# A change to a kernel

A Trainium2 kernel in raw Bass. Each change is traced through the code before it is run; then its result is given, and at the end why.

## The inputs

From the reference program:

~~~python
D_MODEL = 1024
BATCH = 1
SEQ = 256
DEPTH = 2
N_EVEN = (DEPTH + 1) // 2
N_ODD = DEPTH // 2
HEAD_DIM = 64
CONV_W = 3
A_W = D_MODEL // 2
B_W = D_MODEL - A_W
POOL_WINDOWS = (2, 4, 8, 16)
N_POOL = len(POOL_WINDOWS)
POOL_G = B_W // N_POOL
EV_IN_W = 3 * A_W + B_W
MIX_W = A_W + B_W
H_FOX = D_MODEL // (2 * HEAD_DIM)
H_MOBA = D_MODEL // (2 * HEAD_DIM)
H_ATT = H_FOX + H_MOBA
ATT_W = H_ATT * HEAD_DIM
OD_IN_W = 3 * ATT_W + H_FOX
ATTN_SCALE = HEAD_DIM ** -0.5
FOX_Q_BLOCK = 128
MOBA_BLOCK = 256
MOBA_TOPK = 3
MOBA_Q_CHUNK = 32
T5_BUCKETS = 32
T5_MAX_DIST = 128
FORGET_BIAS_INIT = 2.0
D_FF = 2816
RMS_EPS = 1e-6
GRID_W = 64
CTX_LEN = 256
N_MIXERS = 2
N_A = (DEPTH + 1) // 2
N_B = DEPTH // 2
MLA_HEADS = 8
QK_NOPE = 128
QK_ROPE = 64
V_DIM = 128
QK_DIM = QK_NOPE + QK_ROPE
Q_LORA = 384
KV_LORA = 256
ROPE_THETA = 10000.0
Q_BLOCK = 128
GM_CHUNK = 128
GM_GROUPS = 8
GM_HALF = 2 * D_MODEL
GM_GROUP_DIM = GM_HALF // GM_GROUPS
FFN_HIDDEN = 4 * D_MODEL
N_MOD = 6
def setup_inputs(seed=0):
    out = dict(first_inputs(seed))
    for name, value in second_inputs(seed + 1).items():
        if name != "x":
            out[name + "_2"] = value
    return out
def setup_inputs(seed=0):
    import zlib
    import numpy as np
    out = dict(_drawn_inputs(seed))
    spreads = {}
    factors = {'ffn_conv_b': 7.127,
     'ctx_2': 3.587,
     'norm_mix_g_2': 3.264,
     'mla_q_a_norm_2': 8.0,
     'mla_kv_a_norm_2': 8.0,
     'mla_q_norm_2': 8.0,
     'mla_k_norm_2': 8.0,
     'gm_ln_g_2': 5.544,
     'gm_ln_b_2': 24.295,
     'gm_bs_2': 5.722,
     'norm_ffn_g_2': 4.521}
    for name, (base, spread) in spreads.items():
        noise = np.random.default_rng([zlib.crc32(name.encode()), seed]).standard_normal(out[name].shape)
        drawn = base * np.exp(spread * noise) if base else spread * noise
        out[name] = jnp.asarray(drawn.astype(out[name].dtype))
    for name, factor in factors.items():
        out[name] = (out[name] * factor).astype(out[name].dtype)
    return out
~~~

## The kernel

This version passes the check below. Parts that the changes do not touch are left out, as marked.

~~~python
from contextlib import ExitStack
import concourse.bass as bass
from concourse import mybir
F32 = mybir.dt.float32
F32R = mybir.dt.float32r
ALU = mybir.AluOpType
ACT = mybir.ActivationFunctionType
AX = mybir.AxisListType
P = 128
S = 256
TT = S // P
D = 1024
# ... lines 13 to 23 left out
MH = 8
NOPE, ROPE, VD = 128, 64, 128
QKD = NOPE + ROPE
QL, KVL = 384, 256
CTX = 256
KT = (CTX + S) // P
# ... lines 30 to 57 left out
def build(nc, I, out):
    ctx = ExitStack()
    with ctx:
# ... lines 61 to 71 left out
        acc = sb("acc", [P, 5, 1024])
# ... lines 73 to 78 left out
        pe_g = sb("pe_g", [P, 2, ROPE])
# ... lines 80 to 86 left out
        ps = [ctx.enter_context(nc.psum_tensor(f"ps{i}", [P, 512], F32)) for i in range(8)]
# ... lines 88 to 146 left out
        R_STEPS = HID // 256
# ... lines 148 to 176 left out
        T_HEAD = len(width)
# ... lines 178 to 182 left out
        T_WO = len(width)
        for j in range(4):
            add(t_src(I["mla_wo_2"][0], 2), 2, D, j)
        T_RELU0 = add_paired(*relu_sources(0), R_STEPS)
# ... lines 187 to 201 left out
        U_BC1 = U_FFN1 + 32
# ... lines 203 to 207 left out
        hi_done, lo_done, w_used = sem("hi_done"), sem("lo_done"), sem("w_used")
        side_full = [sem(f"side_full{i}") for i in range(SLOTS)]
        side_used = sem("side_used")
# ... lines 211 to 217 left out
        acc_zero, ada_ps, mod_ready = sem("acc_zero"), sem("ada_ps"), sem("mod_ready")
# ... lines 219 to 229 left out
        LA = group("la", "kv_sb", "q_sb", "ksq", "qsq", "psq", "krstd", "qrstd", "kscaled", "qscaled", "lt_ps", "lxf", "lhi", "l_ready", "a_ps", "a_sq",
                   "head_q", "values", "a_rstd", "kn", "qpe", "kq_ps", "kq", "s_ps", "max", "exp", "rec", "p", "t_ps", "pt_a", "pt_d",
                   "o_ps", "ohi", "a_ready")
# ... lines 233 to 244 left out
        def _(sp):
            sp.dma_start(h[:, :, :], I["x"][0].rearrange("(t p) d -> p t d", p=P)).then_inc(in_h, 16)
            def load(t):
                if t >= SLOTS:
                    sp.wait_ge(lo_done, t - SLOTS + 1)
                at, parts = 0, straight[t]
# ... lines 251 to 254 left out
            def load_gated(layer, base):
# ... lines 256 to 259 left out
                with sp.Fori(0, LOOP1 - LOOP0) as i:
# ... lines 261 to 263 left out
                    for m, (src, k, n) in enumerate(views):
                        s = (first + m) % SLOTS
                        sp.wait_ge(lo_done, free[m])
# ... lines 267 to 270 left out
            def load_paired(f, w, base, steps, loop0, loop1):
# ... lines 272 to 274 left out
                with sp.Fori(0, (loop1 - loop0) // 2) as i:
# ... lines 276 to 280 left out
                    for m, (src, k, n) in enumerate(views):
                        s = (first + m) % SLOTS
                        sp.wait_ge(lo_done, free[m])
# ... lines 284 to 309 left out
            for t in range(T_LA, T_RELU0):
                load(t)
            load_paired(*relu_sources(0), T_RELU0, R_STEPS, 2, 14)
# ... lines 313 to 328 left out
        def _(act):
# ... lines 330 to 390 left out
            for m in range(2):
                t = T_EV + 2 + 3 * m
                act.wait_ge(w_used, t + 1)
                nc.scalar.activation(ev_c, ps[(2 + 3 * m) % 4][:, :], ACT.Copy).then_inc(EV["gate"], 1)
# ... lines 395 to 492 left out
            kva = wk(6144, KT * (KVL + ROPE)).rearrange("p (t d) -> p t d", t=KT)
            cq = wk(2048, TT * QL).rearrange("p (t d) -> p t d", t=TT)
            act.wait_ge(LA["a_ps"], 1)
            for t in range(TT):
                nc.scalar.activation(kva[:, t, :], ps[t][:, 0:KVL + ROPE], ACT.Copy).then_inc(LA["kv_sb"], 1)
            norm("lat", h, lambda b: mod[:, 24 + b:25 + b], lambda b: mod[:, 16 + b:17 + b], late=T_LA + 3)
            def kv_squares(t):
                act.wait_ge(LA["kv_sb"], t + 1)
                nc.scalar.activation(wk(KVL * t, KVL), kva[:, t, 0:KVL], ACT.Square, accum_out=st[:, 48 + t:49 + t])\
                    .then_inc(LA["ksq"], 1)
            def rotary_squares(t):
                nc.scalar.activation(wk(KT * KVL + TT * QL + ROPE * t, ROPE), kva[:, t, KVL:], ACT.Square,
# ... lines 505 to 509 left out
            for t in range(TT):
                nc.scalar.activation(kva[:, TT + t, :], ps[6 + t][:, 0:KVL + ROPE], ACT.Copy).then_inc(LA["kv_sb"], 1)
            for t in range(TT, KT):
# ... lines 513 to 518 left out
            for t in range(TT):
                act.wait_ge(LA["q_sb"], t + 1)
                nc.scalar.activation(wk(KT * KVL + QL * t, QL), cq[:, t, :], ACT.Square, accum_out=st[:, 52 + t:53 + t])\
                    .then_inc(LA["qsq"], 1)
            for t in range(TT, KT):
# ... lines 524 to 526 left out
            for b in range(2):
                nc.scalar.activation(lf_kv[:, 512 * b:512 * b + 512], ps[6 + b][:, :], ACT.Copy, scale=col("mla_kv_a_norm_2", b))\
                    .then_inc(LA["lxf"], 1)
            act.wait_ge(LA["lt_ps"], 2)
            for b in range(3):
                nc.scalar.activation(lf_q[:, S * b:S * b + S], ps[5 - b // 2][:, S * (b % 2):S * (b % 2) + S], ACT.Copy,
                                     scale=col("mla_q_a_norm_2", b)).then_inc(LA["lxf"], 1)
# ... lines 534 to 538 left out
            la_v = [v.rearrange("p (t d) -> p t d", t=KT) for v in (wk(3072, 512), wk(3584, 512), acc[:, 2, 512:1024])]
            la_p = wk(4096, 1024).rearrange("p (t k) -> p t k", t=TT)
            la_pt = wk(5120, 1024)
            la_junk = acc[:, 1, :]
            def la_values(i):
                act.wait_ge(LA["head_q"], i + 1)
                for t in range(TT):
                    nc.scalar.activation(la_junk[:, KT * NOPE + QKD * t:KT * NOPE + QKD * t + QKD], ps[2][:, QKD * t:QKD * t + QKD], ACT.Square,
                                         accum_out=st[:, 76 + t:77 + t]).then_inc(LA["a_sq"], 1)
                act.wait_ge(w_used, T_HEAD + i + 1)
                for t in range(KT):
# ... lines 550 to 555 left out
                split(T_HEAD + i + 4)
            def la_transposed(i):
# ... lines 558 to 560 left out
                nc.scalar.activation(la_ktb[p][0:ROPE, :], ps[0][0:ROPE, :], ACT.Copy)
                nc.scalar.activation(la_qt[p][:, 0:S], ps[1][:, 0:S], ACT.Copy, scale=col("mla_q_norm_2"))
                nc.scalar.activation(la_qt[p][0:ROPE, S:2 * S], ps[1][0:ROPE, S:2 * S], ACT.Copy).then_inc(LA["kq"], 1)
            la_values(0)
            la_transposed(0)
            for i in range(MH + 1):
# ... lines 567 to 569 left out
                if i + 1 < MH:
                    la_values(i + 1)
                if i < MH:
# ... lines 573 to 579 left out
                if i + 1 < MH:
                    la_transposed(i + 1)
            for j in range(3):
                split(T_WO + j + 4)
# ... lines 584 to 602 left out
            norm("relu0", h, lambda b: mod[:, 40 + b:41 + b], lambda b: mod[:, 32 + b:33 + b], late=T_RELU0 + 3)
            relu(0, T_RELU0)
# ... lines 605 to 614 left out
            for t in range(TT):
                act.wait_ge(GM["mu"], 1)
                for c in range(4):
                    junk = ps[4 + c][:, :] if t else acc[:, 3 + c // 2, 512 * (c % 2):512 * (c % 2) + 512]
# ... lines 619 to 624 left out
            gm_t = [acc[:, 4, 512 * m:512 * m + 512] for m in range(2)]
# ... lines 626 to 652 left out
        onehot = acc[0:33, 4, 0:511]
        bias_rows = acc[0:8, 4, 512:1023]
        t5_bias = acc[:, 0:3, :].rearrange("p a b -> p (a b)").rearrange("p (h k) -> p h k", h=8)
        flip = acc[:, 3, 512:640]
# ... lines 657 to 662 left out
        at_l = acc[:, 4, 0:512].rearrange("p (b t q) -> p b t q", b=2, t=TT)
        kva = wk(6144, KT * (KVL + ROPE)).rearrange("p (t d) -> p t d", t=KT)
# ... lines 665 to 669 left out
        la_v = [v.rearrange("p (t d) -> p t d", t=KT) for v in (wk(3072, 512), wk(3584, 512), acc[:, 2, 512:1024])]
        la_p = wk(4096, 1024).rearrange("p (t k) -> p t k", t=TT)
        la_pt = wk(5120, 1024)
        la_kn = wk(6144, KT * QKD).rearrange("p (t d) -> p t d", t=KT)
        la_qn = wk(6912, TT * QKD).rearrange("p (t d) -> p t d", t=TT)
        la_kpe = acc[:, 2, 0:KT * ROPE].rearrange("p (t d) -> p t d", t=KT)
        la_rot = acc[:, 2, 256:256 + TT * ROPE].rearrange("p (t d) -> p t d", t=TT)
# ... lines 677 to 680 left out
        gm_t = [acc[:, 4, 512 * m:512 * m + 512] for m in range(2)]
        gm_vs = acc[:, 3, 0:512].rearrange("p (t c) -> p t c", t=TT)
        SEG = [(0, P), (P, 3 * P)]
        @block.vector
        def _(dve):
            steps = [0]
            def chain(ins):
                steps[0] += 1
                ins.then_inc(dve_step, 1)
                dve.wait_ge(dve_step, steps[0])
            def split(t):
# ... lines 692 to 696 left out
                nc.vector.tensor_tensor(w_lo[s][:, 0:w], raw[s][:, 0:w], w_hi[s][:, 0:w].bitcast(F32), ALU.subtract)\
                    .then_inc(lo_done, 1)
            def scale(name, src):
                for t in range(TT):
                    dve.wait_ge(rstd_ready, 2 * RSTD[name] + t + 1)
                    c = RCOL[name] + t
                    nc.vector.tensor_scalar(hs[:, t, :], src[:, t, :], rstd[:, c:c + 1], None, ALU.mult).then_inc(hs_ready, 1)
            def take(name):
                k = NORM[name]
                for i in range(4):
                    dve.wait_ge(xf_ready, 4 * k + i + 1)
                    nc.vector.tensor_copy(xn_hi3[:, 2 * i:2 * i + 2, :], xf[:, 2 * i:2 * i + 2, :]).then_inc(xhi_done, 1)
                    dve.wait_ge(xhi_done, 4 * k + i + 1)
                    nc.vector.tensor_tensor(xn_lo3[:, 2 * i:2 * i + 2, :], xf[:, 2 * i:2 * i + 2, :],
                                            xn_hi3[:, 2 * i:2 * i + 2, :].bitcast(F32), ALU.subtract).then_inc(xn_ready, 1)
            def norm(name, src, late=None):
                scale(name, src)
                if late is not None:
# ... lines 715 to 727 stand in the diff
                            nc.vector.tensor_tensor(tmp, parts[c], gate[:, 512 * c:512 * c + 512], ALU.mult).then_inc(gated_sum, 1)
                            parts[c] = tmp
                    for c in range(2):
                        if gate is not None:
                            products[0] += 1
                            dve.wait_ge(gated_sum, products[0])
                        hv = h[:, t, 512 * c:512 * c + 512]
                        add = nc.vector.tensor_tensor(hv, parts[c], hv, ALU.add)
                    add.then_inc(h_ready, 1)
            def ada(s, slot, kb, also=None):
# ... lines 738 to 740 left out
                if also is not None:
                    nc.vector.scalar_tensor_tensor(acc[:, also, :], tile, cs[:, bass.ds(val(kb + 8), 1)], acc[:, also, :],
                                                   ALU.mult, ALU.add)
                nc.vector.scalar_tensor_tensor(acc[:, slot, :], tile, cs[:, bass.ds(val(kb), 1)], acc[:, slot, :],
                                               ALU.mult, ALU.add).then_inc(side_used, 1)
# ... lines 746 to 750 left out
            def gain_cols(dst, sums, layer, comp, g):
                chain(shift_cols(dst, sums, layer, comp))
                return nc.vector.scalar_tensor_tensor(mod[:, dst:dst + 8], mod[:, dst:dst + 8], 1.0, g, ALU.add, ALU.mult)
            def gate_rows(slot, banks, unit):
                dve.wait_ge(side_full[unit % SLOTS], 16 * (unit // SLOTS + 1))
                for c in range(2):
                    last = nc.vector.tensor_tensor(acc[:, slot, 512 * c:512 * c + 512], ps[banks[c]][:, :],
                                                   side[:, unit % SLOTS, 512 * c:512 * c + 512], ALU.add)
                last.then_inc(side_used, 1)
# ... lines 760 to 774 left out
            chain(nc.vector.tensor_tensor(ev_s0[:, :, 1:272], ev_u[:, :, 1:272], ev_u[:, :, 0:271], ALU.add))
            chain(nc.vector.tensor_tensor(ev_s1[:, :, 3:272], ev_s0[:, 1:4, 3:272], ev_s0[:, 1:4, 1:270], ALU.add))
            chain(nc.vector.tensor_tensor(ev_s0[:, 2:4, 7:272], ev_s1[:, 1:3, 7:272], ev_s1[:, 1:3, 3:268], ALU.add))
            chain(nc.vector.tensor_tensor(ev_s1[:, 2, 15:272], ev_s0[:, 3, 15:272], ev_s0[:, 3, 7:264], ALU.add))
            sums = [ev_s0[:, 0, :], ev_s1[:, 0, :], ev_s0[:, 2, :], ev_s1[:, 2, :]]
            for g in range(4):
                nc.vector.tensor_tensor(ev_p[:, g, 0:16], sums[g][:, 16:32], pool_tab[:, g, :], ALU.mult)
                last = nc.vector.scalar_tensor_tensor(ev_p[:, g, 16:S], sums[g][:, 32:272], 1.0 / (2 << g),
                                                      ev_u[:, g, 32:272], ALU.mult, ALU.subtract)
            chain(last)
            nc.vector.tensor_tensor(ev_p[:, :, 0:16], ev_p[:, :, 0:16], ev_u[:, :, 16:32], ALU.subtract).then_inc(EV["pool_ready"], 1)
            for m in range(2):
                t = T_EV + 2 + 3 * m
                dve.wait_ge(EV["gate"], m + 1)
                dve.wait_ge(w_used, t + 2)
                nc.vector.tensor_tensor(ev_cv[:, :, 2:258], ps[(3 + 3 * m) % 4][:, :].rearrange("p (b t) -> p b t", b=2),
                                        ev_c, ALU.mult).then_inc(EV["prod"], 1)
                split(t + 4)
                dve.wait_ge(EV["tap2"], 2 * m + 2)
                for tap, done in ((1, EV["tap1"]), (0, EV["conv"])):
                    for b in range(2):
                        av = ev_a[:, b * S:b * S + S]
                        nc.vector.scalar_tensor_tensor(av, ev_cv[:, b, tap:tap + S], col("ev_conv_w", 4 * tap + 2 * m + b),
                                                       av, ALU.mult, ALU.add).then_inc(done, 1)
# ... lines 799 to 805 left out
                nc.vector.tensor_tensor(ev_y, ps[(4 + 3 * m) % 4][:, :], ev_a, ALU.mult).then_inc(EV["y"], 1)
# ... lines 807 to 809 left out
                nc.vector.tensor_tensor(a_lo[:, c], ev_y, a_hi[:, c].bitcast(F32), ALU.subtract).then_inc(EV["a_ready"], 1)
            dve.wait_ge(EV["ybhi"], 1)
            nc.vector.tensor_tensor(a_lo[:, 1024:2048], wk(1024, 1024), a_hi[:, 1024:2048].bitcast(F32), ALU.subtract)\
                .then_inc(EV["a_ready"], 1)
# ... lines 814 to 818 left out
            residual("ffn0", T_FFN0 - 1)
            def gated(n, base):
                g = FFN[n]
                def step(j, par, units):
                    u = j * 4 + (base - 2) if j.c else Aff(base)
                    dve.wait_ge(g["a0"], val(j * 2 + 2))
                    for shift, done in ((1, g["tap"]), (2, g["conv"])):
                        for b in range(2):
                            av = f_a0[:, b, shift:S]
                            tap = 2 - shift
                            nc.vector.scalar_tensor_tensor(av, ps[0][:, b * S:b * S + S - shift],
                                                           vcol("ffn_conv_w", j * 2 + (n * 3 * FFB + tap * FFB + b)),
                                                           av, ALU.mult, ALU.add).then_inc(done, 1)
# ... lines 832 to 836 left out
                    nc.vector.tensor_tensor(f_p, ps[1][:, :], f_s, ALU.mult).then_inc(g["prod"], 1)
# ... lines 838 to 840 left out
                    nc.vector.tensor_tensor(a_lo[:, c], f_p, a_hi[:, c].bitcast(F32), ALU.subtract).then_inc(g["a_ready"], 1)
# ... lines 842 to 865 left out
                residual("od" if n == 0 else "final", base + 4 * G_STEPS - 1)
# ... lines 867 to 869 left out
            def at_probs(i):
# ... lines 871 to 875 left out
                for t, (c0, c1) in enumerate(SEG):
                    nc.vector.tensor_scalar(at_s[:, i % 2, c0:c1], at_s[:, i % 2, c0:c1],
                                            st[:, one_over + t:one_over + t + 1], None, ALU.mult)\
                        .then_inc(AT["p"], 1)
            def at_out(i):
                dve.wait_ge(AT["ohi"], i + 1)
                r = HD * (i % 2)
                nc.vector.tensor_tensor(a_lo3[r:r + HD, i // 2, :], ps[4 + i % 2][r:r + HD, 0:S],
                                        a_hi3[r:r + HD, i // 2, :].bitcast(F32), ALU.subtract).then_inc(AT["a_ready"], 1)
            def at_decay(i):
                dve.wait_ge(AT["neg"], 1)
                dve.wait_ge(rows_out, 16)
                for t in range(TT):
                    nc.vector.tensor_scalar(at_l[:, i % 2, t, :], ones, zf[:, 3, 8 * t + i:8 * t + i + 1], None, ALU.mult)\
# ... lines 890 to 908 left out
            dve.wait_ge(ada_ps, 1)
# ... lines 910 to 919 left out
            chain(nc.vector.tensor_scalar(zf[:, 2, :], zf[:, 0, :], 0.0, None, ALU.min))
            nc.vector.scalar_tensor_tensor(zf[:, 1, :], zf[:, 2, :], 2.0, zf[:, 0, :], ALU.mult, ALU.subtract).then_inc(AT["nabs"], 1)
# ... lines 922 to 927 left out
            nc.vector.tensor_scalar(zf[:, 4, :], ps[6][:, 0:16], -1.0, None, ALU.mult).then_inc(AT["f"], 1)
# ... lines 929 to 953 left out
            residual("ffn1", T_FFN1 - 1)
            norm("ffn1", h, late=T_FFN1 + 3)
            gated(1, T_FFN1)
            dve.wait_ge(side_full[U_BC1 % SLOTS], 16 * (U_BC1 // SLOTS + 1))
            for t in range(TT):
                dve.wait_ge(rstd_ready, 2 * RSTD["final"] + t + 1)
                final = nc.vector.scalar_tensor_tensor(h[:, t, :], h[:, t, :], rstd[:, 18 + t:19 + t],
                                                       side[:, U_BC1 % SLOTS, :], ALU.mult, ALU.mult)
                final.then_inc(h_ready, 1)
            dve.wait_ge(ada_ps, 2)
            g_ffn = vec[:, ROW["norm_ffn_g_2"]:ROW["norm_ffn_g_2"] + 8]
            shift_cols(32, ps[3][:, 0:8], 0, 3).then_inc(side_used, 1)
            gain_cols(40, ps[3][:, 8:16], 0, 4, g_ffn).then_inc(mod_ready, 1)
            norm("lat", h, late=T_LA + 3)
            for j in range(4, 6):
                split(T_LA + j)
            dve.wait_ge(LA["krstd"], 1)
            for t in range(KT):
                nc.vector.tensor_scalar(kva[:, t, 0:KVL], kva[:, t, 0:KVL], rstd[:, 20 + t:21 + t], None, ALU.mult)\
                    .then_inc(LA["kscaled"], 1)
# ... lines 974 to 981 stand in the diff
                    last = nc.vector.tensor_tensor(v[1][:, :, :, s, :], v[0][:, :, :, 1 - s, :], v[2][:, :, :, s, :], ALU.mult)
# ... lines 983 to 998 stand in the diff
                dve.wait_ge(LA["a_rstd"], 2 * i + 2)
                dve.wait_ge(LA["values"], i + 1)
                for m in range(2):
                    kv2 = ps[m][:, :].rearrange("p (t d) -> p t d", t=2)
                    r = rstd[:, 28 + 2 * m:30 + 2 * m].unsqueeze(2).to_broadcast([P, 2, NOPE])
                    nc.vector.tensor_tensor(la_kn[:, 2 * m:2 * m + 2, 0:NOPE], kv2[:, :, 0:NOPE], r, ALU.mult)
                nc.vector.tensor_tensor(la_kn[:, :, NOPE:], la_kpe, rstd[:, 28:32].unsqueeze(2).to_broadcast([P, KT, ROPE]),
                                        ALU.mult).then_inc(LA["kn"], 1)
            def la_queries(i):
                dve.wait_ge(LA["a_rstd"], 2 * i + 1)
                for t in range(TT):
                    last = nc.vector.tensor_scalar(la_qn[:, t, :], ps[2][:, QKD * t:QKD * t + QKD], rstd[:, 32 + t:33 + t],
                                                   None, ALU.mult)
                chain(last)
                qpe = la_qn[:, :, NOPE:]
                chain(nc.vector.tensor_tensor(qpe, qpe, pe_g[:, 0:1, :].to_broadcast([P, TT, ROPE]), ALU.mult))
                turn(qpe).then_inc(LA["qpe"], 1)
            la_queries(0)
            la_keys(0)
            split(T_HEAD + 4)
            for i in range(MH + 1):
                if i:
                    dve.wait_ge(LA["t_ps"], i)
                    nc.vector.tensor_copy(la_pt[:, 512:1024], ps[7][:, :]).then_inc(LA["pt_d"], 1)
                    if i < MH:
                        split(T_HEAD + i + 4)
                if i + 1 < MH:
                    la_queries(i + 1)
                    la_keys(i + 1)
                if i < MH:
# ... lines 1029 to 1031 left out
                    chain(last)
                    nc.vector.tensor_scalar(st[:, 82:84], st[:, 80:82], QKD ** -0.5, None, ALU.mult).then_inc(LA["max"], 1)
                if i:
                    dve.wait_ge(LA["ohi"], i)
                    nc.vector.tensor_tensor(a_lo3[:, i - 1, :], ps[6][:, 0:S], a_hi3[:, i - 1, :].bitcast(F32), ALU.subtract)\
                        .then_inc(LA["a_ready"], 1)
                if i < MH:
                    dve.wait_ge(LA["exp"], 2 * i + 2)
                    nc.vector.reciprocal(st[:, 86:88], st[:, 84:86]).then_inc(LA["rec"], 1)
                    dve.wait_ge(LA["rec"], i + 1)
                    for t in range(TT):
                        nc.vector.tensor_scalar(la_p[:, t, :], la_p[:, t, :], st[:, 86 + t:87 + t], None, ALU.mult)\
# ... lines 1044 to 1050 stand in the diff
                    f = j * 2 + (base - 1) if j.c else Aff(base)
                    dve.wait_ge(g["relu"], val(j + 1))
                    nc.vector.tensor_tensor(r_s[par], r_r, r_r, ALU.mult).then_inc(g["sq"], 1)
                    split(f + 4)
                    dve.wait_ge(g["ahi"], val(j + 1))
                    c = slice(par * 512, par * 512 + 512)
                    nc.vector.tensor_tensor(a_lo[:, c], r_s[par], a_hi[:, c].bitcast(F32), ALU.subtract).then_inc(g["a_ready"], 1)
                    if units:
                        kb = j - 2
# ... lines 1060 to 1067 left out
                else:
                    dve.wait_ge(ada_ps, 7)
                    gate_rows(1, (2, 3), U_BC3)
# ... lines 1071 to 1078 left out
            norm("relu0", h, late=T_RELU0 + 3)
            relu(0, T_RELU0)
            residual("gm", T_GMV - 1, acc[:, 4, :])
            dve.wait_ge(ada_ps, 4)
# ... lines 1083 to 1088 left out
            dve.wait_ge(ada_ps, 5)
            gate_rows(2, (4, 5), U_BC2)
# ... lines 1091 to 1098 left out
            chain(nc.vector.tensor_reduce(st[:, 56:58], st[:, 48:56].rearrange("p (t c) -> p t c", t=TT), AX.X, ALU.add))
            nc.vector.tensor_scalar(st[:, 58:60], st[:, 56:58], -1.0 / GMH, None, ALU.mult).then_inc(GM["mu"], 1)
# ... lines 1101 to 1105 left out
            def gm_norm(q):
# ... lines 1107 to 1111 left out
                for t in range(TT):
                    last = nc.vector.scalar_tensor_tensor(vv[t], vv[t], st[:, 58 + t:59 + t], gain, ALU.add, ALU.mult)
                if q % 2:
                    last.then_inc(side_used, 1)
                    dve.wait_ge(side_used, units[0] + 1)
                else:
                    chain(last)
                for t in range(TT):
                    last = nc.vector.scalar_tensor_tensor(vv[t], vv[t], rstd[:, 36 + t:37 + t], shift, ALU.mult, ALU.add)
                if q % 2:
                    last.then_inc(side_used, 1)
                    dve.wait_ge(side_used, units[1] + 1)
                else:
                    chain(last)
# ... lines 1126 to 1128 left out
            def gm_step(j, par, blocks=(), more=True):
                f = j * 2 + (T_GM - 1) if j.c else Aff(T_GM)
                dve.wait_ge(GM["m_ps"], val(j + 1))
                nc.vector.tensor_tensor(gm_t[par].rearrange("p (b q) -> p b q", b=4), ps[2 + par][:, :].rearrange("p (b q) -> p b q", b=4),
                                        gm_bs[:, bass.ds(val(j * P), P)].unsqueeze(1).to_broadcast([P, 4, P]), ALU.add)\
# ... lines 1134 to 1142 left out
                nc.vector.tensor_tensor(gm_t[par], gm_t[par], gm_u, ALU.mult).then_inc(GM["prod"], 1)
                dve.wait_ge(GM["ahi"], val(j + 1))
                c = slice(par * 512, par * 512 + 512)
                nc.vector.tensor_tensor(a_lo[:, c], gm_t[par], a_hi[:, c].bitcast(F32), ALU.subtract).then_inc(GM["a_ready"], 1)
                for n, kb in enumerate(blocks):
                    if n:
                        dve.wait_ge(side_used, U_GM + 2 * kb.c)
# ... lines 1150 to 1169 left out
            residual("relu1", T_RELU1 - 1, acc[:, 2, :])
            dve.wait_ge(ada_ps, 6)
# ... lines 1172 to 1174 left out
            residual("out", N_TILES - 1, acc[:, 1, :])
        @block.tensor
        def _(pe):
            def parts(s, c, n):
                return w_hi[s][:, c:c + n], w_lo[s][:, c:c + n]
            def f_tile(t, bank, fresh=None):
                t = t if isinstance(t, Aff) else Aff(t)
                pe.wait_ge(lo_done, val(t + 1))
                for b in range(2):
                    o = ps[bank][:, b * S:b * S + S]
                    for k in range(KB):
                        if fresh is not None and b == 0 and k % 2 == 0:
                            pe.wait_ge(xn_ready, 4 * NORM[fresh] + k // 2 + 1)
                        hi, lo = parts(t.c % SLOTS, k * 256 + b * P, P)
# ... lines 1189 to 1192 left out
            def t_tile(t, blocks, first, last, x=(a_hi3, a_lo3), free=True, bank0=4, n=D, done=None, ends=False, fresh=None):
                t = t if isinstance(t, Aff) else Aff(t)
                pe.wait_ge(lo_done, val(t + 1))
                cuts = [(c, min(512, n - c)) for c in range(0, n, 512)]
                order = [(m, tt) for m in range(len(blocks)) for tt in range(TT)]
                if ends:
                    order.sort(key=lambda step: step[1])
                for at, (m, tt) in enumerate(order):
                    k = blocks[m]
                    if fresh is not None and tt == 0 and k % 2 == 0:
                        pe.wait_ge(xn_ready, 4 * NORM[fresh] + k // 2 + 1)
                    xh, xl = (y[:, k, tt * P:tt * P + P] for y in x)
                    begin, end = first and m == 0, last and m == len(blocks) - 1
                    for x_part, w_part in ((xh, 0), (xh, 1), (xl, 0)):
                        for c, (c0, cn) in enumerate(cuts):
                            w = parts(t.c % SLOTS, m * n + c0, cn)[w_part]
                            o = ps[bank0 + len(cuts) * tt + c][:, 0:cn]
                            ins = nc.tensor.matmul(o, x_part, w, start=begin and x_part is xh and w_part == 0,
                                                   stop=end and x_part is xl)
                    if ends and at == len(blocks) - 1:
                        ins.then_inc(tok0_done, 1)
                if free:
                    ins.then_inc(w_used, 1)
                elif done is not None:
                    ins.then_inc(done, 1)
# ... lines 1218 to 1226 left out
            def columns(slot, bank, c0):
                for b in range(8):
                    last = nc.tensor.matmul(ps[bank][:, c0 + b:c0 + b + 1], acc[:, slot, b * P:b * P + P], ones[:, 0:1],
                                            start=True, stop=True)
                return last
            def rows(slot, banks):
                for c in range(2):
                    last = nc.tensor.matmul(ps[banks[c]][:, :], ones, acc[:, slot, 512 * c:512 * c + 512], start=True, stop=True)
                return last
# ... lines 1236 to 1243 left out
            free = {4: (EV["pool"], 1), 5: (EV["pool"], 2), 6: (EV["gate"], 1), 7: (EV["prod"], 1)}
# ... lines 1245 to 1249 left out
            pe.wait_ge(EV["gate"], 2)
            pe.wait_ge(EV["y"], 1)
            pe.wait_ge(lo_done, T_POOL + 1)
            for g in range(4):
                o = ps[g // 2][:, (g % 2) * S:(g % 2) * S + S]
                hi, lo = parts(T_POOL % SLOTS, g * P, P)
# ... lines 1256 to 1259 left out
            for j in range(4):
                if j < 3:
                    pe.wait_ge(EV["a_ready"], j + 1)
                t_tile(T_EVO + j, (2 * j, 2 * j + 1), j == 0, j == 3, ends=j == 3)
# ... lines 1264 to 1268 left out
            def gated(n, base):
# ... lines 1270 to 1278 left out
                def t_step(j, par, first=False, last=False):
                    pe.wait_ge(g["a_ready"], val(j + 1))
                    w = j * 4 + (base + 4) if j.c < G_STEPS - 1 else Aff(base + 4 * G_STEPS - 2)
                    t_tile(w, (2 * par,), first, False)
                    t_tile(w + 1, (2 * par + 1,), False, last, ends=last)
# ... lines 1284 to 1300 left out
            pe.wait_ge(side_used, U_FFN1)
# ... lines 1302 to 1306 left out
            columns(3, 4, 24).then_inc(ada_ps, 1)
# ... lines 1308 to 1351 left out
            for j in range(4):
                t_tile(T_V + j, (2 * j, 2 * j + 1), j == 0, j == 3, x=(xn_hi3, xn_lo3))
            pe.wait_ge(AT["v_sb"], 2)
            pe.wait_ge(AT["v_act"], 2)
            for i in range(HEADS):
# ... lines 1357 to 1364 left out
                if i >= 2:
                    pe.wait_ge(AT["a_ready"], i - 1)
# ... lines 1367 to 1370 left out
            pe.wait_ge(AT["a_ready"], HEADS)
            for j in range(4):
                t_tile(T_ODO + j, (2 * j, 2 * j + 1), j == 0, j == 3, ends=j == 3)
# ... lines 1374 to 1376 left out
            kv_tile = dict(x=xn, n=KVL + ROPE)
            pe.wait_ge(xn_ready, 4 * NORM["ctx"] + 4)
            t_tile(T_LA, range(4), True, False, free=False, bank0=0, **kv_tile)
            t_tile(T_LA + 1, range(4, 8), False, True, free=False, bank0=0, done=LA["a_ps"], **kv_tile)
            pe.wait_ge(side_used, U_BC1)
            columns(1, 3, 0)
            columns(2, 3, 8).then_inc(ada_ps, 1)
            pe.wait_ge(LA["kv_sb"], 2)
            norm("lat")
            t_tile(T_LA, range(4), True, False, bank0=6, fresh="lat", **kv_tile)
            t_tile(T_LA + 1, range(4, 8), False, True, bank0=6, fresh="lat", **kv_tile)
            t_tile(T_LA + 2, range(4), True, False, x=xn, bank0=4, n=QL)
            t_tile(T_LA + 3, range(4, 8), False, True, x=xn, bank0=4, n=QL)
            pe.wait_ge(LA["kscaled"], KT)
            for b in range(2):
# ... lines 1392 to 1409 stand in the diff
                        hi, lo = parts((T_HEAD + i) % SLOTS, base + k * n, n)
                        xh, xl = (y[:, k, m * P:m * P + P] for y in x)
                        nc.tensor.matmul(where(m), xh, hi, start=k == 0, stop=False)
                        nc.tensor.matmul(where(m), xh, lo, start=False, stop=False)
# ... lines 1414 to 1424 stand in the diff
                pe.wait_ge(LA["kn"], i + 1)
                for t in range(KT):
                    nc.tensor.transpose(ps[3][:, t * P:t * P + P], la_kn[:, t, 0:NOPE], ident)
                    nc.tensor.transpose(ps[0][0:ROPE, t * P:t * P + P], la_kn[:, t, NOPE:], ident)
                pe.wait_ge(LA["qpe"], i + 1)
                for t in range(TT):
                    nc.tensor.transpose(ps[1][:, t * P:t * P + P], la_qn[:, t, 0:NOPE], ident)
                    last = nc.tensor.transpose(ps[1][0:ROPE, S + t * P:S + t * P + P], la_qn[:, t, NOPE:], ident)
                last.then_inc(LA["kq_ps"], 1)
            def la_scores(i):
                q = la_qt[i % 2]
                pe.wait_ge(LA["kq"], i + 1)
                if i:
                    pe.wait_ge(LA["exp"], 2 * i)
                for t in range(TT):
                    nc.tensor.matmul(ps[4 + t][:, :], q[:, t * P:t * P + P], la_kta[i % 2], start=True, stop=False)
                    last = nc.tensor.matmul(ps[4 + t][:, :], q[0:ROPE, S + t * P:S + t * P + P], la_ktb[i % 2][0:ROPE, :],
                                            start=False, stop=True)
                last.then_inc(LA["s_ps"], 1)
            def la_weights(i):
                pe.wait_ge(LA["p"], 2 * i + 2)
                if i:
                    pe.wait_ge(LA["a_ready"], i)
                for k in range(KT):
                    for t in range(TT):
                        c = (k % 2) * S + t * P
                        last = nc.tensor.transpose(ps[6 + k // 2][:, c:c + P], la_p[:, t, k * P:k * P + P], ident)
                last.then_inc(LA["t_ps"], 1)
            def la_sums(i):
                pe.wait_ge(LA["pt_a"], i + 1)
                pe.wait_ge(LA["pt_d"], i + 1)
                for k in range(KT):
# ... lines 1457 to 1481 stand in the diff
                    if j.c >= 2:
                        pe.wait_ge(g["relu"], val(j - 1))
                    f_tile(j * 2 + (base - 1) if j.c else Aff(base), par, fresh=f"relu{n}" if j.c == 0 else None)
                def t_step(j, par, first=False, last=False):
                    pe.wait_ge(g["a_ready"], val(j + 1))
                    w = j * 2 + (base + 2) if j.c < R_STEPS - 1 else Aff(base + 2 * R_STEPS - 1)
                    t_tile(w, (2 * par, 2 * par + 1), first, last, ends=last)
                f_step(Aff(0), 0)
                f_step(Aff(1), 1)
                if n == 1:
                    rows(1, (2, 3)).then_inc(ada_ps, 1)
# ... lines 1493 to 1502 left out
            norm("relu0")
            relu(0, T_RELU0)
            pe.wait_ge(side_used, U_BC2)
            columns(0, 3, 0)
            columns(1, 3, 8)
            columns(3, 3, 16).then_inc(ada_ps, 1)
            norm("gm")
            rows(2, (4, 5)).then_inc(ada_ps, 1)
            for c in range(4):
                if c == 3:
                    pe.wait_ge(side_used, U_BC2 + 1)
                if c == 2:
                    pe.wait_ge(GM["ws"], 2)
                for m in range(2):
                    t_tile(T_GMV + 2 * c + m, range(4 * m, 4 * m + 4), m == 0, m == 1, x=xn, bank0=GM_BANK[c], n=512,
# ... lines 1518 to 1537 left out
            def gm_t_step(j, par, first=False, last=False):
                pe.wait_ge(GM["a_ready"], val(j + 1))
                w = j * 2 + (T_GM + 2) if j.c < GM_STEPS - 1 else Aff(T_GM + 2 * GM_STEPS - 1)
                t_tile(w, (2 * par, 2 * par + 1), first, last, ends=last)
# ... lines 1542 to 1558 left out
            pe.wait_ge(side_used, U_BC3)
            columns(0, 3, 0).then_inc(ada_ps, 1)
# ... lines 1561 to 1563 left out
        def _(pool):
            done = [0]
            def chain(ins):
                done[0] += 1
                ins.then_inc(pool_step, 1)
                pool.wait_ge(pool_step, done[0])
            def root(c0, n, parts):
                at = c0
                for c, m, count in parts:
                    chain(nc.gpsimd.tensor_scalar(rs[:, at:at + m], st[:, c:c + m], 1.0 / count, EPS, ALU.mult, ALU.add))
# ... lines 1574 to 1580 left out
            def side_load(s, src, free=None):
                s = s if isinstance(s, Aff) else Aff(s)
                if s.c >= SLOTS:
                    pool.wait_ge(side_used, val(s - (SLOTS - 1)) if free is None else free)
# ... lines 1585 to 1588 left out
            def side_loop(u0, layer, comp0, n_comp, trips):
                per = SLOTS // n_comp
                with pool.Fori(0, trips) as i:
                    for m in range(SLOTS):
                        s = Aff(u0 + SLOTS + m, i, SLOTS)
                        pool.wait_ge(side_used, val(s - (SLOTS - 1)))
# ... lines 1595 to 1600 left out
            chain(nc.gpsimd.memset(rel[:, :], 1.0))
# ... lines 1602 to 1608 left out
            pool.dma_start(pe_g[:, 0, :], I["mla_q_norm_2"][0, NOPE:QKD].partition_broadcast(P)).then_inc(in_small, 16)
            pool.dma_start(pe_g[:, 1, :], I["mla_k_norm_2"][0, NOPE:QKD].partition_broadcast(P)).then_inc(in_small, 16)
            nc.gpsimd.memset(acc[:, 0:4, :], 0.0).then_inc(acc_zero, 1)
# ... lines 1612 to 1626 left out
            pool.wait_ge(AT["a_ready"], HEADS)
            nc.gpsimd.memset(acc[:, 0:4, :], 0.0).then_inc(acc_zero, 1)
# ... lines 1629 to 1633 left out
            side_load(U_BC1, I["final_norm_g"].partition_broadcast(P))
            side_load(U_BC1 + 1, bias_row(0, 2))
            side_load(U_BC1 + 2, bias_row(0, 5))
            row_rstd("final")
            row_rstd("lat")
            pool.wait_ge(LA["ksq"], KT)
            root(20, KT, [(48, KT, KVL)]).then_inc(LA["krstd"], 1)
# ... lines 1641 to 1644 left out
            pool.wait_ge(LA["psq"], KT)
            for i in range(MH):
                pool.wait_ge(LA["a_sq"], 6 * i + 2)
                chain(nc.gpsimd.tensor_scalar(rs[:, 32:34], st[:, 76:78], 1.0 / QKD, EPS, ALU.mult, ALU.add))
                nc.gpsimd.tensor_tensor(rstd[:, 32:34], rs[:, 32:34], half[:, 0:2], ALU.pow).then_inc(LA["a_rstd"], 1)
                pool.wait_ge(LA["a_sq"], 6 * i + 6)
                chain(nc.gpsimd.tensor_tensor(rs[:, 28:32], st[:, 72:76], st[:, 64:68], ALU.add))
                chain(nc.gpsimd.tensor_scalar(rs[:, 28:32], rs[:, 28:32], 1.0 / QKD, EPS, ALU.mult, ALU.add))
                nc.gpsimd.tensor_tensor(rstd[:, 28:32], rs[:, 28:32], half[:, 0:4], ALU.pow).then_inc(LA["a_rstd"], 1)
            row_rstd("relu0")
            pool.wait_ge(h_ready, H_READY["relu0"] + 2)
            nc.gpsimd.memset(acc[:, 0:4, :], 0.0).then_inc(acc_zero, 1)
# ... lines 1657 to 1666 left out
            nc.gpsimd.memset(acc[:, 0:2, :], 0.0).then_inc(acc_zero, 1)
# ... lines 1668 to 1681 left out
def constants():
# ... lines 1683 to 1693 left out
    half = ROPE // 2
# ... lines 1695 to 1701 left out
    c[:, C_COS:C_COS + P] = np.cos(ang).reshape(TT, P, ROPE).transpose(1, 0, 2).reshape(P, P)
    c[:, C_SIN:C_SIN + P] = (np.sin(ang) * sign).reshape(TT, P, ROPE).transpose(1, 0, 2).reshape(P, P)
# ... lines 1704 to 1734 left out
~~~

## The check

Each version is built for the chip and then run in the instruction-level simulator with its race detector on. The run must end, and the outputs must be finite and agree with the reference within bounds. A version can fail by a data race, a semaphore race, a deadlock, NaN or inf, wrong values, a read of memory that it has not written, or a refusal by the build. The simulator fills memory that was never written with NaN and refuses most reads of bytes that still belong to an earlier tile. The race detector takes semaphore waits and drains, with what follows from them, as order. Queue order serves between TensorE's matmuls and transposes, except in the row-tile case below; on another engine it does not order a compute instruction's write after an earlier compute instruction's read, whatever the distance. It also counts as data races, when nothing orders them, two engines on one PSUM bank and 32-partition quadrant, reads included; two matmuls from different row tiles of one tiling mode into one bank and quadrant; and two Pool instructions in which different Q7 cores both read or both write the same 16 partitions, the cores being counted from each operand's start partition. A wait on an engine's compute instruction covers its earlier compute instructions. Most reads of SBUF or PSUM bytes last written under another tensor's name are refused, padding included.

## Change 1, to the kernel above

~~~diff
--- before.py
+++ after.py
@@ -715,13 +715,13 @@
                     split(late)
                 take(name)
             products = [0]
-            def residual(name, last, gate=None):
+            def residual(name, last, gate=None, bank0=4):
                 for t in range(TT):
                     if t == 0:
                         dve.wait_ge(tok0_done, RESIDUAL[name] + 1)
                     else:
                         dve.wait_ge(w_used, last + 1)
-                    parts = [ps[4 + 2 * t + c][:, :] for c in range(2)]
+                    parts = [ps[bank0 + 2 * t + c][:, :] for c in range(2)]
                     if gate is not None:
                         for c in range(2):
                             tmp = wk(4096 + D * t + 512 * c, 512)
@@ -974,8 +974,6 @@
             dve.wait_ge(LA["qrstd"], 1)
             for t in range(TT):
                 nc.vector.tensor_scalar(cq[:, t, :], cq[:, t, :], rstd[:, 24 + t:25 + t], None, ALU.mult).then_inc(LA["qscaled"], 1)
-            dve.wait_ge(LA["kv_sb"], 4)
-            chain(nc.vector.tensor_tensor(la_kpe, kva[:, :, KVL:], pe_g[:, 1:2, :].to_broadcast([P, KT, ROPE]), ALU.mult))
             def turn(x):
                 v = [y.rearrange("p t (a s c) -> p t a s c", a=2, s=2) for y in (x, la_rot, sin)]
                 for s in range(2):
@@ -983,16 +981,17 @@
                 chain(last)
                 chain(nc.vector.tensor_tensor(x, x, cos, ALU.mult))
                 return nc.vector.tensor_tensor(x, x, la_rot, ALU.add)
-            chain(turn(la_kpe[:, TT:KT, :]))
             for n, (c, lf) in enumerate(((slice(0, 1024), lf_kv), (slice(1024, 1792), lf_q))):
                 dve.wait_ge(LA["lxf"], 5 if n else 2)
                 nc.vector.tensor_copy(xn_hi[:, c], lf).then_inc(LA["lhi"], 1)
                 dve.wait_ge(LA["lhi"], n + 1)
                 nc.vector.tensor_tensor(xn_lo[:, c], lf, xn_hi[:, c].bitcast(F32), ALU.subtract).then_inc(LA["l_ready"], 1)
-                if n == 0:
-                    dve.wait_ge(ada_ps, 3)
-                    gate_rows(0, (2, 3), U_BC1 + 1)
-                    gate_rows(4, (0, 1), U_BC1 + 2)
+            dve.wait_ge(LA["kv_sb"], 4)
+            chain(nc.vector.tensor_tensor(la_kpe, kva[:, :, KVL:], pe_g[:, 1:2, :].to_broadcast([P, KT, ROPE]), ALU.mult))
+            chain(turn(la_kpe[:, TT:KT, :]))
+            dve.wait_ge(ada_ps, 3)
+            gate_rows(0, (6, 7), U_BC1 + 1)
+            gate_rows(4, (4, 5), U_BC1 + 2)
             split(T_LA + 6)
             split(T_LA + 7)
             def la_keys(i):
@@ -1044,7 +1043,7 @@
                             .then_inc(LA["p"], 1)
             for j in range(3):
                 split(T_WO + j + 4)
-            residual("relu0", T_RELU0 - 1, acc[:, 0, :])
+            residual("relu0", T_RELU0 - 1, acc[:, 0, :], bank0=0)
             def relu(n, base):
                 g = RELU[n]
                 def step(j, par, units):
@@ -1392,18 +1391,16 @@
                 for t in range(KT):
                     last = nc.tensor.transpose(ps[6 + b][:, t * P:t * P + P], kva[:, t, b * P:b * P + P], ident)
             last.then_inc(LA["lt_ps"], 1)
-            rows(3, (0, 1))
             pe.wait_ge(LA["qscaled"], TT)
             for b in range(3):
                 for t in range(TT):
                     c = S * (b % 2) + t * P
                     last = nc.tensor.transpose(ps[5 - b // 2][:, c:c + P], cq[:, t, b * P:b * P + P], ident)
             last.then_inc(LA["lt_ps"], 1)
-            rows(0, (2, 3)).then_inc(ada_ps, 1)
+            pe.wait_ge(LA["lxf"], 2)
+            rows(0, (6, 7))
             ckv = [y[:, 0:1024].rearrange("p (k t) -> p k t", k=2) for y in (xn_hi, xn_lo)]
             cqt = [y[:, 1024:1792].rearrange("p (k t) -> p k t", k=3) for y in (xn_hi, xn_lo)]
-            pe.wait_ge(LA["l_ready"], 2)
-            pe.wait_ge(side_used, U_BC1 + 3)
             def la_project(i, x, nk, tiles, base, n, where):
                 for m in range(tiles):
                     for k in range(nk):
@@ -1414,11 +1411,14 @@
                         last = nc.tensor.matmul(where(m), xl, hi, start=False, stop=k == nk - 1)
                 return last
             def la_project_q(i):
-                pe.wait_ge(lo_done, T_HEAD + i + 1)
+                if i:
+                    pe.wait_ge(lo_done, T_HEAD + i + 1)
                 la_project(i, cqt, 3, TT, 512, QKD, lambda m: ps[2][:, QKD * m:QKD * m + QKD]).then_inc(LA["head_q"], 1)
             def la_project_kv(i):
                 if i:
                     pe.wait_ge(LA["kq"], i)
+                else:
+                    pe.wait_ge(lo_done, T_HEAD + 1)
                 la_project(i, ckv, 2, KT, 0, 256, lambda m: ps[m // 2][:, 256 * (m % 2):256 * (m % 2) + 256])\
                     .then_inc(w_used, 1)
             def la_transpose(i):
@@ -1457,25 +1457,35 @@
                     last = nc.tensor.matmul(ps[6][:, 0:S], la_v[i % 3][:, k, :], la_pt[:, k * S:k * S + S],
                                             start=k == 0, stop=k == KT - 1)
                 last.then_inc(LA["o_ps"], 1)
+            def la_output(j):
+                pe.wait_ge(LA["a_ready"], 2 * j + 2)
+                t_tile(T_WO + j, (2 * j, 2 * j + 1), j == 0, j == 3, bank0=0, ends=j == 3)
+            pe.wait_ge(LA["l_ready"], 1)
+            la_project_kv(0)
+            pe.wait_ge(LA["lxf"], 5)
+            rows(3, (4, 5)).then_inc(ada_ps, 1)
+            pe.wait_ge(LA["l_ready"], 2)
             la_project_q(0)
-            la_project_kv(0)
+            pe.wait_ge(side_used, U_BC1 + 3)
             la_transpose(0)
-            for i in range(MH + 1):
-                if i + 1 < MH:
-                    la_project_q(i + 1)
+            for i in range(MH - 1):
+                la_project_q(i + 1)
                 if i:
                     la_weights(i - 1)
-                if i + 1 < MH:
-                    la_project_kv(i + 1)
-                if i < MH:
-                    la_scores(i)
+                la_project_kv(i + 1)
+                la_scores(i)
                 if i:
                     la_sums(i - 1)
-                if i + 1 < MH:
-                    la_transpose(i + 1)
-            pe.wait_ge(LA["a_ready"], MH)
-            for j in range(4):
-                t_tile(T_WO + j, (2 * j, 2 * j + 1), j == 0, j == 3, ends=j == 3)
+                la_transpose(i + 1)
+            la_scores(MH - 1)
+            la_weights(MH - 2)
+            la_output(0)
+            la_sums(MH - 2)
+            la_output(1)
+            la_weights(MH - 1)
+            la_output(2)
+            la_sums(MH - 1)
+            la_output(3)
             def relu(n, base):
                 g = RELU[n]
                 def f_step(j, par):
~~~

### Trace

1. The hunks in order.
- Vector `residual` gains `bank0`; it reads `ps[bank0 + 2*t + c]`.
- The `kv_sb` wait, the `la_kpe` product and its `turn` move below the `lxf` loop.
- The `gate_rows` calls follow them, now on banks (6,7) for `acc` slot 0 and (4,5) for slot 4.
- `residual("relu0")` reads banks 0 to 3.
- PE: `rows(3, (0, 1))` leaves; `rows(0, (6, 7))` runs behind `lxf` ≥ 2 without an increment; the `l_ready` and `side_used` waits move.
- The `lo_done` wait of head 0 moves from `la_project_q` to `la_project_kv`.
- New `la_output(j)` writes banks 0 to 3; `rows(3, (4, 5))` carries `ada_ps`; head 7 is peeled and interleaved with `la_output`.

2. `rows` into the new banks. Do they overwrite banks ScalarE still reads? `lxf` has one producer: two copies out of `ps[6 + b]` give 1 and 2, three copies out of `ps[5 - b // 2]` (banks 5, 5, 4) give 3 to 5. `rows(0, (6, 7))` stands behind `lxf` ≥ 2 and `rows(3, (4, 5))` behind `lxf` ≥ 5. Both close. `ada_ps` reaches 3 on the last matmul of `rows(3)`; the Trainium skill, "TensorE: Matmul & The Clock Gate", states that matmuls complete in program order, so that increment also covers `rows(0)`. Slot 0 still pairs with unit `U_BC1 + 1` and the sums of slot 3 with `U_BC1 + 2`.

3. `gate_rows` writes and later bank reuse. `gate_rows(0)` writes `acc[:, 0]`, which `rows(0)` read; `dve.wait_ge(ada_ps, 3)` orders it. The two calls raise `side_used` to `U_BC1 + 3`, and PE waits for that before `la_transpose(0)`. The next PE writes to banks 4 to 7 are `la_scores(0)` and `la_weights(0)`, both later.

4. `la_project_kv(0)` runs early, into banks 0 and 1. It reads `ckv`, columns 0:1024, covered by `l_ready` ≥ 1, and its weights by `lo_done` ≥ `T_HEAD + 1`. `T_HEAD` is `T_LA + 4` (four tiles `T_LA` to `T_LA + 3`, and `split(T_LA + 7)` precedes `split(T_HEAD + 4)`); `split(T_LA + 4)` runs before the `krstd` wait, so no cycle forms. Banks 0 and 1 were last read by ScalarE's `xf` copies in `norm("lat")`, ordered through `xf_ready`, Vector's `take` and the `xn_ready` waits of `t_tile` with `fresh="lat"`. `la_project_q(0)` follows on the same queue behind the same `lo_done` wait and `l_ready` ≥ 2. Bank 2 is no longer a `gate_rows` bank.

5. The move of `la_kpe`. It reads `kva[:, :, KVL:]`; `la_kn` is the same `wk(6144, ...)` region, written in `la_keys(0)`, and the `chain` steps come first. `la_kpe` writes `acc[:, 2, 0:256]`, read earlier by `columns(2, 3, 8)`, covered by `ada_ps` ≥ 2. Does ScalarE's head 0, released earlier by `w_used`, touch these bytes? `la_values(0)` first waits `head_q` ≥ 1, then writes `la_junk` = `acc[:, 1]` and `la_v[0]` = `wk(3072, 512)`. The definitions of `lf_kv` and `lf_q` are left out; `head_q` ≥ 1 implies `l_ready` ≥ 2, so Vector's reads of both are finished. ScalarE now runs beside `gate_rows`, on banks 2, 0, 1 against 6, 7, 4, 5, and on slot 1 against slots 0, 2, 4: disjoint.

6. The loop, i = 0 to 6, has the old body with every `i + 1 < MH` branch true. Trip 0: q(1), kv(1), scores(0), transpose(1). Trip 6: q(7), weights(5), kv(7), scores(6), sums(5), transpose(7). One order changes at the head: kv(0) before q(0). `w_used` reaches `T_HEAD + 1` before q(0) has read the same slot's weights.

7. Does that early `w_used` free the slot too soon? Before, `w_used` on kv(i) covered q(i) by queue order. Now kv(0) increments it while `la_project_q(0)` has yet to read `w_hi` and `w_lo` of slot `T_HEAD % SLOTS`. That slot is next written by the split of tile `T_HEAD + SLOTS`. The lookahead of 4 in `split(T_HEAD + i + 4)` and in `split(t + 4)` after `w_used` fits four slots; `SLOTS` itself is left out. ScalarE's split is `split(T_HEAD + i + 4)` at the end of `la_values(0)`, behind `act.wait_ge(LA["head_q"], 1)`, which covers q(0). Vector's `split(T_HEAD + 4)` follows `la_queries(0)`, behind `a_rstd` ≥ 1, from `a_sq` ≥ 2, from `head_q` ≥ 1. Both writers are ordered after q(0), so the suspicion closes.

8. Tail order for deadlock. PE: scores(7), weights(6), output(0), sums(6), output(1), weights(7), output(2), sums(7), output(3).
- scores(7) needs `kq` ≥ 8 and `exp` ≥ 14, both produced without weights(6): ScalarE's trip 6 ends with `la_transposed(7)`.
- weights(6) needs `p` ≥ 14 and `a_ready` ≥ 6, from Vector's trip 6.
- output(0) needs `lo_done` ≥ `T_WO + 1`; `T_WO` = `T_HEAD + 8` is split for i = 4. Tiles `T_WO + 1` to `+ 3` are `T_HEAD + 9` to `+ 11`; Vector splits the last in trip 7 after `t_ps` ≥ 7, which weights(6) gives, and ScalarE's half came in `la_values(7)`.
- sums(6) needs `pt_d` ≥ 7, from Vector's trip 7. weights(7) needs `a_ready` ≥ 7 from sums(6). output(3) needs 8 from sums(7).
- The loops `split(T_WO + j + 4)` come after trip 8 on both engines and need `w_used` from output(0) to (2), already issued.
No cycle appears.

9. `la_output` on banks 0 to 3. `t_tile` with `bank0=0`, two cuts, writes `ps[2*tt + c]`. Last readers in head 7: ScalarE's `la_transposed(7)` reads banks 0 and 1 and signals `kq` = 8 on its last instruction; its bank 3 copy lies in lines left out ahead of that instruction. `la_values(7)` reads banks 2, 0, 1 earlier on the same engine. Vector's `la_queries(7)` and `la_keys(7)` are covered by `qpe` ≥ 8 and `kn` ≥ 8 in `la_transpose(7)`. `pe.wait_ge(LA["kq"], i + 1)` in `la_scores(7)` precedes output(0), so all are ordered.

10. Accumulation across the interleave. The Trainium skill, "PSUM — Partial Sum Buffer", says a starting matmul clears written-bits only in its own bank. Weights and sums touch banks 6 and 7, so the open groups in 0 to 3 survive. output(j) reads blocks 2j, 2j+1 behind `a_ready` ≥ 2j+2: 2, 4, 6, 8. `w_used` still increments in tile order: kv(7) gives `T_WO`, then four outputs.

11. scores(7) ahead of weights(6). Scores write banks 4 and 5; earlier readers are exp(6) (`exp` ≥ 14) and the max step that precedes it. `la_p` is rewritten for head 7 after weights(6) reads it; ScalarE's trip-7 waits (lines 567 to 579) are left out. Vector's write of `la_p` in trip 7 follows `t_ps` ≥ 7. Previously `s_ps` = 8 itself implied weights(6) by PE order; now it does not, and ScalarE's own `t_ps` wait for the `pt_a` copy is not printed.

12. After the residual. Vector reads banks 0 to 3 behind `tok0_done` and `w_used`; while it reads 0 and 1, PE finishes banks 2 and 3. The next PE writes, in `norm("relu0")`, depend on `hs_ready`, which follows the updated `h`.

13. Weighing. No printed line yields a fault. The riskiest new access is `la_output(0)` overwriting banks 0 to 3, closed by `pe.wait_ge(LA["kq"], i + 1)`. The open point is step 11, resting on unprinted lines. The forecast is a pass.

Verdict before the run: it passes the check (chance of passing: 73 in 100).

### Result

The version passed the check.

## Why change 1 passed

A near version failed with a data race:

~~~text
PsumBankConflict: PSUM bank conflict (core 0): DVE READ(ps7) and the earlier PE WRITE(ps7) both use PSUM bank 7, partitions 0-31, and nothing orders them: the earlier instruction is PE instruction #4745 and engine DVE is only synchronized with PE instructions through #4733.
Prior Instruction I-7449 :  PE Matmult out=[dt.float32@ps7_set:[[512, 128], [1, 512]]] in=[dt.float32r@w_hi1_set+512:[[2048, 128], [1, 512]], dt.float32r@a_lo_set+128:[[2048, 128], [1, 128]]] start_tensor_calc=False stop_tensor_calc=False tile_size=(128, 128) tile_position=(0, 0) 
[cut]
~~~

From that version to this one (the hunks that bear on the fault; 6 others are left out):

~~~diff
--- before.py
+++ after.py
@@ -716,5 +716,5 @@
                 take(name)
             products = [0]
-            def residual(name, last, gate=None):
+            def residual(name, last, gate=None, bank0=4):
                 for t in range(TT):
                     if t == 0:
@@ -722,5 +722,5 @@
                     else:
                         dve.wait_ge(w_used, last + 1)
-                    parts = [ps[4 + 2 * t + c][:, :] for c in range(2)]
+                    parts = [ps[bank0 + 2 * t + c][:, :] for c in range(2)]
                     if gate is not None:
                         for c in range(2):
@@ -1045,5 +1044,5 @@
             for j in range(3):
                 split(T_WO + j + 4)
-            residual("relu0", T_RELU0 - 1, acc[:, 0, :])
+            residual("relu0", T_RELU0 - 1, acc[:, 0, :], bank0=0)
             def relu(n, base):
                 g = RELU[n]
@@ -1460,7 +1460,12 @@
             def la_output(j):
                 pe.wait_ge(LA["a_ready"], 2 * j + 2)
-                t_tile(T_WO + j, (2 * j, 2 * j + 1), j == 0, j == 3, ends=j == 3)
+                t_tile(T_WO + j, (2 * j, 2 * j + 1), j == 0, j == 3, bank0=0, ends=j == 3)
+            pe.wait_ge(LA["l_ready"], 1)
+            la_project_kv(0)
+            pe.wait_ge(LA["lxf"], 5)
+            rows(3, (4, 5)).then_inc(ada_ps, 1)
+            pe.wait_ge(LA["l_ready"], 2)
             la_project_q(0)
-            la_project_kv(0)
+            pe.wait_ge(side_used, U_BC1 + 3)
             la_transpose(0)
             for i in range(MH - 1):
~~~

The riskiest place is the peeled tail, where `la_output(j)` accumulates the output projection across four calls while the last heads still use banks 6 and 7: `la_weights` transposes into `ps[6 + k // 2]`, and Vector copies `ps[7][:, :]` into `la_pt` behind only `dve.wait_ge(LA["t_ps"], i)`. The line that keeps it right is `bank0=0` in `la_output`. `t_tile` writes `ps[bank0 + len(cuts) * tt + c]`, so the sums land in banks 0 to 3, and `residual("relu0", ..., bank0=0)` reads them there.

The near version kept the default `bank0=4`, giving banks 4 to 7. The message names a 512-column matmul into `ps7` from `w_hi1` at +512 and `a_lo` at +128: block 0, `tt` 1, cut 1, likely the last matmul of that block in `la_output(0)`. I-7449 is #4745, twelve instructions past #4733, where DVE's synchronization ends. That matches the twelve matmuls of block 0 (two token tiles, three products, two cuts) issued after `la_weights(MH - 2)`. The read is likely Vector's `la_pt` copy.

The rule comes from the message and the Trainium skill, "PSUM — Partial Sum Buffer": two engines on one bank and quadrant need an ordering, or the chip raises a collision when they access it at the same time. Before the change, `pe.wait_ge(LA["a_ready"], MH)` protected banks 4 to 7. Behaviour on a chip: not run.

The trace in hindsight. The forecast was right, and steps 9 and 10 decided it: the outputs go to banks 0 to 3 behind `kq` ≥ 8, while weights and sums stay in banks 6 and 7. Step 8 says the splits after trip 8 "need `w_used` from output(0) to (2)". Those splits cover tiles `T_WO + 4` to `T_WO + 6`. With the four slots of step 7, they reuse the slots of `T_WO` to `T_WO + 2`, and by that count the statement holds; it rests on the unprinted `split` and `SLOTS`. Steps 5, 7, 9 and 11 rested on left-out lines. The run settles step 11 for the simulator: ScalarE's rewrite of `la_p` for head 7 is ordered after `la_weights(MH - 2)`.

To carry over. When a long PSUM accumulation is moved earlier and interleaved with other work, compute the banks it writes from its default arguments and check them against every bank the interleaved steps still write or read. Move the final reader's bank index with it.
